# A change to a kernel

A Trainium2 kernel in Tile. Each change is traced through the code before it is run; then its result is given, and at the end why.

## The inputs

From the reference program:

~~~python
D_MODEL = 1024
BATCH = 1
SEQ = 256
DEPTH = 2
D_MIX = D_MODEL
HEAD_DIM = 64
A_HEADS = 6
A_DIM = A_HEADS * HEAD_DIM
IDX_HEADS = 4
IDX_DIM = 64
TOPK_MAX = 256
Q_BLOCK = 128
B_HEADS = 6
B_DK = 64
B_DV = 64
B_DIM = B_HEADS * B_DV
HGRN_CHUNK = 64
C_GROUPS = 4
C_DIM = D_MIX - A_DIM - B_DIM
C_GROUP_DIM = C_DIM // C_GROUPS
C_CHUNK = 128
ROPE_THETA = 10000.0
F_DENSE = 2816
N_EXPERTS = 8
TOP_K = 2
F_EXPERT = 3584
N_DENSE = (DEPTH + 1) // 2
N_MOE = DEPTH // 2
EPS = 1e-6
IN_WIDTHS = (A_DIM, HEAD_DIM, HEAD_DIM, IDX_HEADS * IDX_DIM, IDX_DIM, IDX_HEADS, B_HEADS * B_DK, B_HEADS * B_DK, B_HEADS * B_DV, B_HEADS * B_DV, 2 * C_DIM)
IN_DIM = sum(IN_WIDTHS)
kernel_name = "hybrid_dsa_hgrn2_gmlp_moe_block"
_drawn_inputs = setup_inputs
def setup_inputs(seed: int = 0) -> dict:
    key = jax.random.key(seed)
    ks = jax.random.split(key, 24)
    nrm = lambda k, shape, s: jax.random.normal(k, shape, jnp.float32) * s
    x = nrm(ks[0], (BATCH, SEQ, D_MODEL), 1.0)
    c = nrm(ks[1], (BATCH, D_MODEL), 1.0)
    offsets = jax.random.randint(ks[2], (BATCH, 1), 0, 4096, dtype=jnp.int32)
    positions = offsets + jnp.arange(SEQ, dtype=jnp.int32)[None, :]
    return {
        "x": x,
        "c": c,
        "positions": positions,
        "w_ada": nrm(ks[3], (DEPTH, D_MODEL, 6 * D_MODEL), 0.5 * D_MODEL ** -0.5),
        "b_ada": nrm(ks[4], (DEPTH, 6 * D_MODEL), 0.02),
        "g_norm_mix": 1.0 + nrm(ks[5], (DEPTH, D_MODEL), 0.02),
        "g_norm_ffn": 1.0 + nrm(ks[6], (DEPTH, D_MODEL), 0.02),
        "w_in": nrm(ks[7], (DEPTH, D_MODEL, IN_DIM), D_MODEL ** -0.5),
        "w_out": nrm(ks[8], (DEPTH, D_MIX, D_MODEL), D_MIX ** -0.5),
        "hgrn_lb_logits": nrm(ks[9], (DEPTH, B_HEADS * B_DK), 0.5),
        "hgrn_out_norm": 1.0 + nrm(ks[10], (DEPTH, B_DV), 0.02),
        "gmlp_vnorm_g": 1.0 + nrm(ks[11], (DEPTH, C_DIM), 0.02),
        "gmlp_vnorm_b": nrm(ks[12], (DEPTH, C_DIM), 0.02),
        "gmlp_w_s": nrm(ks[13], (DEPTH, C_GROUPS, C_CHUNK, C_CHUNK), C_CHUNK ** -0.5),
        "gmlp_b_s": 1.0 + nrm(ks[14], (DEPTH, C_GROUPS, C_CHUNK), 0.02),
        "ffn_w_gate": nrm(ks[15], (N_DENSE, D_MODEL, F_DENSE), D_MODEL ** -0.5),
        "ffn_w_up": nrm(ks[16], (N_DENSE, D_MODEL, F_DENSE), D_MODEL ** -0.5),
        "ffn_w_down": nrm(ks[17], (N_DENSE, F_DENSE, D_MODEL), F_DENSE ** -0.5),
        "moe_w_router": nrm(ks[18], (N_MOE, D_MODEL, N_EXPERTS), D_MODEL ** -0.5),
        "moe_w_gate": nrm(ks[19], (N_MOE, N_EXPERTS, D_MODEL, F_EXPERT), D_MODEL ** -0.5),
        "moe_w_up": nrm(ks[20], (N_MOE, N_EXPERTS, D_MODEL, F_EXPERT), D_MODEL ** -0.5),
        "moe_w_down": nrm(ks[21], (N_MOE, N_EXPERTS, F_EXPERT, D_MODEL), F_EXPERT ** -0.5),
        "g_final": 1.0 + nrm(ks[22], (D_MODEL,), 0.02),
    }
def setup_inputs(seed=0):
    import zlib
    import numpy as np
    out = dict(_drawn_inputs(seed))
    spreads = {}
    factors = {'g_norm_mix': 3.318,
     'g_norm_ffn': 3.084,
     'hgrn_out_norm': 7.275,
     'gmlp_vnorm_g': 8.0,
     'gmlp_vnorm_b': 23.982,
     'gmlp_b_s': 8.0,
     'g_final': 8.046}
    for name, (base, spread) in spreads.items():
        noise = np.random.default_rng([zlib.crc32(name.encode()), seed]).standard_normal(out[name].shape)
        drawn = base * np.exp(spread * noise) if base else spread * noise
        out[name] = __import__('jax').numpy.asarray(drawn.astype(out[name].dtype))
    for name, factor in factors.items():
        out[name] = (out[name] * factor).astype(out[name].dtype)
    return out
~~~

## The kernel

This version passes the check below. Parts that the changes do not touch are left out, as marked.

~~~python
import math
from contextlib import ExitStack
import concourse.bass as bass
import concourse.tile as tile
from concourse import mybir
from concourse._compat import with_exitstack
F32 = mybir.dt.float32
F32R = mybir.dt.float32r
BF16 = mybir.dt.bfloat16
I32 = mybir.dt.int32
U32 = mybir.dt.uint32
AF = mybir.ActivationFunctionType
OP = mybir.AluOpType
AX = mybir.AxisListType
PSUM = bass.MemoryType.PSUM
P = 128
S = 256
D = 1024
KC = D // P
NL = 2
F_DENSE = 2816
F_EXP = 3584
NE = 8
NTOP = 64
EPS = 1e-6
LEVELS = (64, 32, 16, 8, 4, 2, 1)
FINE = LEVELS[2:]
G_BF, G_BG, G_BQ, G_IQ, G_TB, G_AQ, G_CU, G_CV = range(8)
WARM = 4
GROUPS = "bf bg bq iq tb aq cu cv".split()
C_ID, C_TRI, C_ONE, C_IOTA = (P * i for i in range(4))
C_MEAN = 4 * P
C_I8 = C_MEAN + 1
C_HALF = C_I8 + NE
C_FRQ = C_HALF + 1
C_SGN = C_FRQ + 1
C_RHO = C_SGN + 1
C_W = C_RHO + NE
F_SW32, F_SW64, F_INV, F_TRIL = (P * i for i in range(4))
F_RST = 4 * P
F_BLK = F_RST + S
F_W = F_BLK + 2
NEG = -1.0e30
ORDER = ["bf bg bq iq ada ada tb ada aq cu cv ada", "bf iq bq tb aq cu bg cv"]
AHEAD = 3
ADA1 = 11
PRIORITY = {"hgrn": 60}
CYCLE = "raw hold late1 raw raw late2 raw sp0 sp1 sp2".split()
CAP = 96
TURNS = [7, 6, 0, 5, 1, 4, 2, 3]
PARTS = [(1, 64, 0), (2, 32, 64)]
NEXT = 4
SENT = -3.0e38
MAGIC = 12582912.0
TWO_PI_A = 6.28125
TWO_PI_B = 0.0019350051879882812
TWO_PI_C = 2.0 * math.pi - TWO_PI_A - TWO_PI_B
@with_exitstack
def trunk(ctx: ExitStack, tc: tile.TileContext, I, out):
    nc = tc.nc
    V, A, G, T = nc.vector, nc.scalar, nc.gpsimd, nc.tensor
    base = ctx.enter_context(tc.tile_pool(name="base", bufs=1))
    rawp = ctx.enter_context(tc.tile_pool(name="rawp", bufs=4))
    hold = ctx.enter_context(tc.tile_pool(name="hold", bufs=1))
    tiny = ctx.enter_context(tc.tile_pool(name="tiny", bufs=2))
    front = ctx.enter_context(ExitStack())
    wp = front.enter_context(tc.tile_pool(name="wp", bufs=4))
    fbase = front.enter_context(tc.tile_pool(name="fbase", bufs=1))
    fp = front.enter_context(tc.tile_pool(name="fp", bufs=1))
    sml = front.enter_context(tc.tile_pool(name="sml", bufs=2))
    ps = ctx.enter_context(tc.tile_pool(name="ps", bufs=1, space=PSUM))
    def ph(name, w=512):
        return ps.tile([P, 512], F32, tag="ph", name=name, bufs=2)[:, :w]
    def pt(name, w=512):
        return ps.tile([P, 512], F32, tag="pt", name=name, bufs=2)[:, :w]
    def pb(name, w=512):
        return ps.tile([P, 512], F32, tag="pb", name=name, bufs=3)[:, :w]
    def pc(name, w=512):
        return ps.tile([P, 512], F32, tag="pc", name=name, bufs=1)[:, :w]
    late1 = hold.tile([P, 4096], F32, tag="late1", name="late1")
    late2 = hold.tile([P, 4096], F32, tag="late2", name="late2")
    def three(t, i, n=3):
        return t[:, i * S:(i + n) * S].rearrange("p (a s) -> p a s", a=n)
# ... lines 84 to 87 left out
    R_ = three(late2, 0, 6)
# ... lines 89 to 91 left out
    def load_raw(src, name, cuts=1):
        n = 1
        for s in src.shape[1:]:
            n *= s
        t = rawp.tile([P, 4096], F32, tag="raw", name=name)
        v = t[:, :n]
        if len(src.shape) == 3:
            src = src.rearrange("p k n -> p (k n)")
        n //= cuts
        for i in range(cuts):
            nc.sync.dma_start(v[:, i * n:(i + 1) * n], src[:, i * n:(i + 1) * n])
        return v
    def late(ins):
        tc.keep_in_program_order(ins)
    def split(v, name, pin=False):
        n = v.shape[1]
        hi = wp.tile([P, 1024], F32R, tag="whi", name="h_" + name)[:, :n]
        lo = wp.tile([P, 1024], F32R, tag="wlo", name="l_" + name)[:, :n]
        A.copy(hi, v)
        x = V.tensor_tensor(lo, v, hi.bitcast(F32), op=OP.subtract)
        if pin:
            late(x)
        return hi, lo
    def mm3(o, a, b, first, last):
        T.matmul(o, a[0], b[0], start=first, stop=False)
        T.matmul(o, a[1], b[0], start=False, stop=False)
        T.matmul(o, a[0], b[1], start=False, stop=last)
    condb = fbase.tile([P, D], F32, name="condb")
    nc.sync.dma_start(condb, I["c"].to_broadcast([P, D]))
    bada = fbase.tile([P, NL, 48], F32, name="bada")
    A.dma_start(bada, I["b_ada"])
    gn = base.tile([P, 2 * NL + 1, KC], F32, name="gn")
    A.dma_start(gn, I["gn"])
    cst = base.tile([P, C_W], F32, name="cst")
    G.dma_start(cst, I["cst"])
    csf = fbase.tile([P, F_W], F32, name="csf")
    xT = base.tile([P, KC, S], F32, name="xT")
    A.dma_start(xT, I["xT"])
    posi = fp.tile([P, S], I32, tag="rz", name="posi", bufs=2)
    G.dma_start(posi, I["pos"].to_broadcast([P, S]))
    lbl = fbase.tile([P, NL, 3], F32, name="lbl")
    G.dma_start(lbl, I["lbl"])
    lmask = fbase.tile([P, len(FINE), 64], I32, name="lmask")
    gv = fbase.tile([P, NL, 2, 2], F32, name="gv")
    onorm = fbase.tile([P, NL], F32, name="onorm")
    wr = fbase.tile([P, KC, NE], F32, name="wr")
    ident = cst[:, C_ID:C_ID + P]
    ones = cst[:, C_ONE:C_ONE + P]
    iota = cst[:, C_IOTA:C_IOTA + P]
    def rsqrt(x, n, name, pool=tiny):
        a = pool.tile([P, n], F32, tag=f"rs_a{n}", name="rsa" + name)
        y = pool.tile([P, n], F32, tag=f"rs_y{n}", name="rsy" + name)
        V.tensor_scalar(a, x, EPS, None, op0=OP.add)
        G.tensor_tensor(y, a, cst[:, C_HALF:C_HALF + 1].to_broadcast([P, n]), op=OP.pow)
        return y
    A.activation(condb, condb, AF.Silu)
    mods = [[(base if l else fbase).tile([P, KC], F32, name=f"mod{l}_{i}") for i in range(6)] for l in range(NL)]
    def ada(l, j):
        w = load_raw(I["w_ada"][l, j], f"ada{l}_{j}", 4 if l == 0 and j < 4 else 1)
        i, c = j // 2, 4 * (j % 2)
        m = mods[l][i]
        for q in range(4):
            sc = w[:, q * D:(q + 1) * D]
            V.tensor_tensor_reduce(sc, sc, condb, scale=1.0, scalar=0.0,
                                   op0=OP.mult, op1=OP.add, accum_out=m[:, c + q:c + q + 1])
        V.tensor_tensor(m[:, c:c + 4], m[:, c:c + 4], bada[:, l, 4 * j:4 * j + 4], op=OP.add)
    def ada_steps(l, j):
# ... lines 159 to 162 left out
        for q in range(4):
            sc = w[:, q * D:(q + 1) * D]
            x = V.tensor_tensor_reduce(sc, sc, condb, scale=1.0, scalar=0.0,
                                       op0=OP.mult, op1=OP.add, accum_out=m[:, c + q:c + q + 1])
            late(x)
            if q < 3:
                yield
        V.tensor_tensor(m[:, c:c + 4], m[:, c:c + 4], bada[:, l, 4 * j:4 * j + 4], op=OP.add)
    def mod(l, i):
        return mods[l][i]
    class Norm:
        def __init__(self, name, bank=pc, tmp=None, direct=False):
            self.name, self.n, self.bank, self.route, self.direct = name, 0, bank, None, direct
            self.tmp = tmp or (lambda k: sml.tile([P, S], F32, tag="sq", name=f"sq{name}{k}", bufs=2))
        def mean(self, v, first, last):
            for t in range(2):
                T.matmul(self.acc[:, t:t + 1], v[:, t * P:(t + 1) * P], cst[:, C_MEAN:C_MEAN + 1],
                         start=first and t == 0, stop=last, skip_group_check=True)
        def square(self, k):
# ... lines 182 to 184 left out
            if first and not self.direct:
                s_ = self.sum = sml.tile([P, S], F32, tag="sqs", name="sqs" + self.name, bufs=1)
            else:
                s_ = self.tmp(k)
            A.activation(s_, xT[:, k], AF.Square)
            if self.direct:
                self.mean(s_, first, last)
# ... lines 192 to 199 left out
            self.n += 1
        def rsqrt(self):
            return rsqrt(self.acc[:, 0:2], 2, self.name)
        def factor(self):
            y = self.rsqrt()
            rb = pb("rb" + self.name, S)
            for t in range(2):
                T.matmul(rb[:, t * P:(t + 1) * P], y[:, t:t + 1].to_broadcast([P, P]), ident, start=True, stop=True)
            return rb
    def norm_mod(norm, gain, sc, sh, name):
        rb = norm.factor()
        tc.no_sync_barrier()
        am = sml.tile([P, KC], F32, tag="am", name="am" + name)
        V.scalar_tensor_tensor(am, sc, 1.0, gain, op0=OP.add, op1=OP.mult)
        both = hold.tile([P, 2, KC, S], F32R, tag="hold", name="h" + name)
        hi, lo = both[:, 0], both[:, 1]
        for k in range(KC):
            v = R_[:, k] if k < 6 else fp.tile([P, S], F32, tag="score", name=f"nv{name}{k}", bufs=2)
            V.scalar_tensor_tensor(v, xT[:, k], am[:, k:k + 1], rb, op0=OP.mult, op1=OP.mult)
            A.activation(hi[:, k], v, AF.Identity, bias=sh[:, k:k + 1])
            V.scalar_tensor_tensor(lo[:, k], v, sh[:, k:k + 1], hi[:, k].bitcast(F32),
                                   op0=OP.add, op1=OP.subtract)
        return hi, lo
    def rope_tables():
        ct = cos_
        st = fp.tile([P, S], F32, name="sinT")
        ang = sml.tile([P, S], F32, tag="sq", name="ang", bufs=2)
        n = sml.tile([P, S], F32, tag="sq", name="angn", bufs=2)
# ... lines 228 to 230 left out
        V.tensor_scalar(n, n, MAGIC, None, op0=OP.subtract)
# ... lines 232 to 235 left out
        V.tensor_scalar(st, st, cst[:, C_SGN:C_SGN + 1], None, op0=OP.mult)
        A.activation(ct, ang, AF.Sin, scale=0.5)
        V.tensor_tensor(ct, ct, ct, op=OP.mult)
        V.tensor_scalar(ct, ct, -2.0, 1.0, op0=OP.mult, op1=OP.add)
        return ct, st
    lbs = fbase.tile([P, NL, 2, 3], F32, name="lbs")
    def lower_bounds():
        e = sml.tile([P, NL, 3], F32, tag="lbe", name="lbe")
        m = sml.tile([P, 3], F32, tag="lbm", name="lbm")
# ... lines 245 to 252 left out
        c1 = sml.tile([P, 3], F32, tag="lbc", name="lbc")
# ... lines 254 to 260 left out
    def tick(n=1):
        for _ in range(n):
            for g in list(side):
                with tc.high_priority(offset=PRIORITY.get(g.__name__, 0)):
                    done = next(g, g) is g
                if done:
                    side.remove(g)
    def drain():
        while side:
            tick()
    early = {}
    def first_piece(w, ncol, name):
        early[name] = split(w[:, :D // ncol * ncol], f"{name}0")
    def pieces(w, ncol, name):
        kk = D // ncol
        for k in range(KC):
            if k % kk == 0:
                if k:
                    tick()
                piece = early.pop(name, None) or split(w[:, k * ncol:min(k + kk, KC) * ncol], f"{name}{k}")
            yield tuple(x[:, (k % kk) * ncol:(k % kk + 1) * ncol] for x in piece)
        tick()
# ... lines 283 to 301 left out
    def proj_tok(w, h, ncol, name, put):
        os = [pb(f"{name}p{t}", ncol) for t in range(2)]
        for k, wk in enumerate(pieces(w, ncol, name)):
            for t, o in enumerate(os):
                mm3(o, tuple(x[:, k, t * P:(t + 1) * P] for x in h), wk, k == 0, k == KC - 1)
        for t, o in enumerate(os):
            put(t, o)
    def gmlp_bias(l, gbs, gw):
        G.tensor_tensor(gw, gw, csf[:, F_TRIL:F_TRIL + P].unsqueeze(1).to_broadcast([P, 4, P]), op=OP.mult)
        yield
        o = pc(f"gs{l}", S)
        for g in range(4):
            T.matmul(o[64 * (g % 2):64 * (g % 2) + 64, P * (g // 2):P * (g // 2) + P], ones[:, :64], gw[:, g],
                     start=True, stop=True)
        for c in range(2):
            V.scalar_tensor_tensor(gbs[:, c], o[:, c * P:(c + 1) * P], gv[:, l, 1, c:c + 1], gbs[:, c],
                                   op0=OP.mult, op1=OP.add)
    def gmlp(l, uT, vt, gbs, gw):
        bn = sml.tile([P, 2, 6], F32, tag="bn", name=f"bn{l}")
        mv = sml.tile([P, 2, 2], F32, tag="mv", name=f"mv{l}")
# ... lines 322 to 330 left out
        for g2 in range(2):
# ... lines 332 to 337 left out
            m = fp.tile([P, S], F32, tag="rz", name=f"gx{l}_{g2}", bufs=2)
# ... lines 339 to 343 left out
    def hgrn(l, qz, kkT, lf, at, vtok, sg, done):
# ... lines 345 to 360 left out
        V.tensor_tensor(bk, b, bk, op=OP.subtract)
        def factors(w):
            nb = 768 // (2 * w)
            X = hx_[LEVELS.index(w) % 2]
            Z = fp.tile([P, 3, 2, 2, 64], F32, tag=("sig", "hZ")[LEVELS.index(w) % 2], name=f"hZ{l}_{w}")
            v4 = lambda t: t.rearrange("p a (n h w) -> p (a n) h w", h=2, w=w)
            b4, x4 = v4(b), v4(X)
            ref = b4[:, :, 0, w - 1:w].to_broadcast([P, nb, w])
            V.tensor_tensor(x4[:, :, 0], ref, v4(bk)[:, :, 0], op=OP.subtract)
            V.tensor_tensor(x4[:, :, 1], b4[:, :, 1], ref, op=OP.subtract)
            A.activation(X, X, AF.Exp)
            mult_z(Z, X, w)
            return X, Z
        def mult_z(Z, X, w):
            for e in range(2):
                V.tensor_tensor(Z[:, :, :, e].rearrange("p a t (n w) -> p a t n w", w=w),
                                X.rearrange("p a (t n h w) -> p a t n h w", t=2, h=2, w=w)[:, :, :, :, 1],
                                qz[:, :, e].rearrange("p a (t n h w) -> p a t n h w", t=2, h=2, w=w)[:, :, :, :, 1],
                                op=OP.mult)
        def products(w, XZ):
            X, Z = XZ
# ... lines 382 to 397 left out
        XZ = None
        for li, w in enumerate(LEVELS):
# ... lines 400 to 402 left out
            XZ = nx
# ... lines 404 to 409 left out
        Z = fp.tile([P, 3, 2, P], F32, tag="hZ", name=f"hZ{l}_x")
        V.tensor_tensor(Z, n[:, :, P:].unsqueeze(2).to_broadcast([P, 3, 2, P]), qz[:, :, :, P:], op=OP.mult)
        yield
        ax = fp.tile([P, 3, 2, P], F32, tag="kkT", name=f"ax{l}")
# ... lines 414 to 425 left out
        for hp in range(3):
# ... lines 427 to 434 left out
            sq = sml.tile([P, S], F32, tag="sq", name=f"hsq{l}_{hp}", bufs=2)
# ... lines 436 to 449 left out
    def topk(l, R, kB, iws, bias):
        scores = {}
        for t in (1, 0):
            n = (t + 1) * P
            tq = slice(t * P, t * P + P)
            rel = fp.tile([P, 4, S], F32, tag="pT", name=f"rel{l}_{t}")[:, :, :n]
# ... lines 456 to 474 left out
        def round_(t, r):
            m8 = sml.tile([P, 8], F32, tag=f"m8{t}", name=f"m8_{l}{t}{r}")
            V.max(m8, scores[t])
            V.match_replace(scores[t], m8, scores[t], SENT)
        def close(t):
            sc = scores[t]
            V.tensor_scalar(sc, sc, -2.0e38, NEG, op0=OP.is_gt, op1=OP.mult)
            tq = slice(t * P, t * P + P)
            V.tensor_tensor(sc[:, tq], sc[:, tq], csf[:, F_INV:F_INV + P], op=OP.add)
            chosen.add((l, t))
# ... lines 485 to 491 left out
    def attend(l, t, R, kB, vtok, bias, oa):
# ... lines 493 to 498 left out
        else:
            both = fp.tile([P, 2, 6, P], F32, tag="pT", name=f"at{l}_{t}")
            lg, pT = both[:, 0], both[:, 1:2]
        mx = sml.tile([P, 6], F32, tag="mx", name=f"mx{l}_{t}")
        sm = sml.tile([P, 6], F32, tag="sm", name=f"sm{l}_{t}")
# ... lines 504 to 520 left out
        if t:
            pT = fp.tile([P, 2, 6, P], F32, tag="pT", name=f"pT{l}_{t}")
# ... lines 523 to 538 left out
    def w_in(l, g):
        return load_raw(I[f"w_in{g}"][l], f"win{l}_{g}")
    def ahead(l):
        gs = [n for n in ORDER[l].split() if n != "ada"][:AHEAD]
        for n in gs:
            win[l, GROUPS.index(n)] = w_in(l, GROUPS.index(n))
        first_piece(win[l, GROUPS.index(gs[0])], 384, f"{gs[0]}{l}")
    def mixers(l, h, adas, norm, nxt):
        vt = fp.tile([P, 2, S], F32, tag="vt", name=f"vt{l}")
        uT = fp.tile([P, 2, S], F32, tag="uT", name=f"uT{l}")
        gbs = fp.tile([P, 2, P], F32, tag="gbs", name=f"gbs{l}")
# ... lines 550 to 552 left out
        gw = fp.tile([P, 4, P], F32, tag="gw", name=f"gw{l}")
        G.dma_start(gw, I["gw"][l])
        side.append(gmlp_bias(l, gbs, gw))
        def W(g):
            return win.pop((l, g), None) or w_in(l, g)
        sig = fp.tile([P, 3, S], F32, tag="sig", name=f"sig{l}")
        kkT = fp.tile([P, 3, S], F32, tag="kkT", name=f"kkT{l}")
        if l == 0:
            neg = hb_
        sg = fp.tile([P, 3, S], F32, tag="sg", name=f"sg{l}")
# ... lines 563 to 565 left out
        at = fp.tile([P, 2, 6, P], F32, tag="at", name=f"at{l}")
        R = R_
        kB = kB_
        vb = vb_
        avt = fp.tile([P, 2, 64], F32, tag="avt", name=f"avt{l}")
        iws = sml.tile([P, 2, 4], F32, tag="iws", name=f"iws{l}")
        bias = [fp.tile([P, S], F32, tag="score", name=f"sc{l}_{t}", bufs=2) for t in range(2)]
# ... lines 573 to 575 left out
        def more():
            if adas:
                ada(l, adas.pop(0))
        def put_bf(c, o):
            lb, om = lbs[:, l, 0, c:c + 1], lbs[:, l, 1, c:c + 1]
            A.activation(sig[:, c], o, AF.Sigmoid)
            A.activation(kkT[:, c], o, AF.Sigmoid, scale=-1.0)
            if l == 0:
                V.tensor_scalar(neg[:, c], o, 41.4465316, 0.0, op0=OP.add, op1=OP.min)
            A.activation(sig[:, c], sig[:, c], AF.Identity, scale=om, bias=lb)
            V.tensor_scalar(sig[:, c], sig[:, c], 1.0e-18, None, op0=OP.max)
            V.tensor_scalar(kkT[:, c], kkT[:, c], om, 1.0e-18, op0=OP.mult, op1=OP.max)
        def rope(c, o):
            z = fp.tile([P, S], F32, tag="rz", name=f"rz{l}_{c}", bufs=2)
            A.copy(z, o)
            sw = pt(f"rsw{l}_{c}", S)
            T.matmul(sw, csf[:, F_SW32:F_SW32 + P], z, start=True, stop=True)
            G.tensor_tensor(z, z, ct, op=OP.mult)
            V.tensor_tensor(R[:, c], sw, st, op=OP.mult)
            G.tensor_tensor(R[:, c], z, R[:, c], op=OP.add)
        def put_tok(t, o):
            A.copy(vb[:, t], o[:, :384])
            V.tensor_copy(avt[:, t], o[:, 384:448])
            V.tensor_scalar(iws[:, t], o[:, 448:452], 0.0625, None, op0=OP.mult)
        def put_q(c, o):
            for e in range(2):
                rows = slice(64 * e, 64 * e + 64)
                A.copy(qz[rows, c, e], o[rows])
        def do_bf():
            proj_feat(W(G_BF), h, 384, f"bf{l}", put_bf, l == 1)
        def do_bg():
            proj_feat(W(G_BG), h, 384, f"bg{l}", lambda c, o: A.activation(sg[:, c], o, AF.Silu))
            gated.add(("gate", l))
        def do_bq():
            A.preload_act_table_set("natural_log_exp_and_others")
            A.activation(sig, sig, AF.Ln)
            if l == 0:
                V.tensor_tensor(sig, sig, neg, op=OP.add)
            proj_feat(W(G_BQ), h, 384, f"bq{l}", put_q)
            side.append(hgrn(l, qz, kkT, sig, at, vb, sg, obs.append))
        def do_iq():
            proj_feat(W(G_IQ), h, 384, f"iq{l}", lambda c, o: rope(3 + c, o))
            o = pt(f"ksw{l}", S)
            T.matmul(o, csf[:, F_SW64:F_SW64 + P], R[:, 5], start=True, stop=True)
            A.copy(kB, o)
        def do_tb():
            proj_tok(W(G_TB), h, 452, f"tb{l}", put_tok)
            gated.add(("tok", l))
            side.append(topk(l, R, kB, iws, bias))
        def do_aq():
            proj_feat(W(G_AQ), h, 384, f"aq{l}", rope)
            oa = fp.tile([P, 3, S], F32, tag="oa", name=f"oa{l}")
            oas.append(oa)
            for t in (0, 1):
                side.append(attend(l, t, R, kB, avt, bias, oa))
        def do_cu():
            proj_feat(W(G_CU), h, 256, f"cu{l}", lambda c, o: A.activation(uT[:, c], o, AF.Gelu))
        def do_cv():
            proj_tok(W(G_CV), h, 256, f"cv{l}", lambda t, o: A.activation(vt[:, t], o, AF.Gelu))
            side.append(gmlp(l, uT, vt, gbs, gw))
# ... lines 636 to 645 left out
        def parts(ks, src, tags):
            p = [fp.tile([P, len(ks), S], F32R, tag=t, name=f"m{t}{l}") for t in tags]
            A.copy(p[0], src)
            V.tensor_tensor(p[1], src, p[0].bitcast(F32), op=OP.subtract)
            for i, k in enumerate(ks):
                mix[k] = tuple(x[:, i] for x in p)
        turns = (((3, 4, 5), lambda: obs[0], ("at", "kkT"), lambda: obs),
                 ((6, 7), lambda: uT, ("gw", "vt"), lambda: ("mlp", l) in gated))
        def out_steps(turns):
            for ks, src, tags, ready in turns:
                while not ready():
                    yield
                parts(ks, src(), tags)
                for k in ks:
                    accumulate(l, acc, mix[k], w, k)
                    yield
# ... lines 662 to 686 left out
    def accumulate(l, acc, mix, w, k):
        i = (3, 4, 5, 6, 7).index(k)
        x = split(w[i // 4][:, (i % 4) * D:(i % 4 + 1) * D], f"wok{k}", True)
        l_first = not acc
        if l_first:
            acc.extend(bank(f"wo{l}_{i}") for i, bank in enumerate((pb, pb, pb, pc)))
        for m in range(KC):
            o = acc[m % 4][:, (m // 4) * S:(m // 4) * S + S]
            sl = slice(m * P, m * P + P)
            T.matmul(o, x[0][:, sl], mix[0], start=l_first and m < 4, stop=False, skip_group_check=True)
            T.matmul(o, x[1][:, sl], mix[0], start=False, stop=False, skip_group_check=True)
            T.matmul(o, x[0][:, sl], mix[1], start=False, stop=False, skip_group_check=True)
    def add_gated(k, o, gate):
        V.scalar_tensor_tensor(xT[:, k], o, gate[:, k:k + 1], xT[:, k], op0=OP.mult, op1=OP.add)
    ffn = {}
    def w_ffn(f):
        ffn[f] = load_raw(I["ffn"][f], f"ffn{f}")
        if f == 0:
            early["f0_0"] = split(ffn[f][:, :D], "f0_0")
    def dense_ffn(h, gate, adas, norm, nxt):
        acc = [(ph, ph, pt, pt)[i](f"fa{i}") for i in range(4)]
        nf = F_DENSE // P
        def up(f):
# ... lines 710 to 728 left out
            a = fp.tile([P, S], F32, tag="rz", name=f"fact{f}", bufs=2)
            A.activation(a, pp[0], AF.Silu)
            V.tensor_tensor(a, a, pp[1], op=OP.mult)
            ah = fp.tile([P, S], F32R, tag="score", name=f"fah{f}", bufs=2)
            al = sml.tile([P, S], F32R, tag="sq", name=f"fal{f}", bufs=2)
# ... lines 734 to 736 left out
        def down(f, w, ah, al):
            dn = split(w[:, 2 * D:3 * D], f"f{f}_2")
            for m in range(KC):
                o = acc[m % 4][:, (m // 4) * S:(m // 4) * S + S]
                sl = slice(m * P, m * P + P)
                first = f == 0 and m < 4
                T.matmul(o, dn[0][:, sl], ah, start=first, stop=False, skip_group_check=True)
                T.matmul(o, dn[1][:, sl], ah, start=False, stop=False, skip_group_check=True)
                T.matmul(o, dn[0][:, sl], al, start=False, stop=f == nf - 1, skip_group_check=True)
# ... lines 746 to 760 left out
    def to_tokens(k):
        f, q = divmod(k, 4)
        if k == 0:
            rt["v"] = [fp.tile([P, 6, S], F32, tag="pT", name="xg0"), fp.tile([P, 2, S], F32, tag="oa", name="xg1")]
            rt["tok"] = {}
        if q == 0:
            for t in range(2):
                rt["tok"][f, t] = ((ph, pt), (pt, pb))[f][t](f"ht{t}{f}")
        v = rt["v"][k // 6][:, k % 6]
        A.activation(v, xT[:, k], AF.Copy, scale=rt["am"][:, k:k + 1])
        for t in range(2):
            T.transpose(rt["tok"][f, t][:, q * P:(q + 1) * P], v[:, t * P:(t + 1) * P], ident)
    def first_moe(norm):
        am = rt["am"] = base.tile([P, KC], F32, name="amr")
        V.scalar_tensor_tensor(am, mod(1, 4), 1.0, gn[:, 3], op0=OP.add, op1=OP.mult)
        o = pt("rsh", NE)
        v = fbase.tile([P, KC, NE], F32, name="rshk")
        V.tensor_tensor(v, wr, mod(1, 3).unsqueeze(2).to_broadcast([P, KC, NE]), op=OP.mult)
        u = fbase.tile([P, NE], F32, name="rshs")
        V.tensor_reduce(u, v.rearrange("p k e -> p e k"), axis=AX.X, op=OP.add)
        T.matmul(o, ones, u, start=True, stop=True)
        sh = rt["shift"] = base.tile([P, NE], F32, name="rshift")
        V.tensor_copy(sh, o)
        norm.route = sml.tile([P, KC, NE], F32, name="rw", bufs=1)
        V.tensor_tensor(norm.route, wr, am.unsqueeze(2).to_broadcast([P, KC, NE]), op=OP.mult)
    def ahead_moe():
        early["w"] = load_raw(I["mg"][0, 0], "mg0_0")
    def moe(norm):
        NB = F_EXP // 512
        mst = ctx.enter_context(ExitStack())
        mp = mst.enter_context(tc.tile_pool(name="mp", bufs=1, reuse_waits="tile"))
        loads = []
        def load(src, name, cuts=1):
            tag = CYCLE[len(loads) % len(CYCLE)]
            loads.append(name)
            pool = rawp if tag == "raw" else mp if tag[:2] == "sp" else hold
            t = pool.tile([P, 4096], F32, tag=tag, name=name)
            if len(src.shape) == 3:
                src = src.rearrange("p k n -> p (k n)")
            n = 4096 // cuts
            for i in range(cuts):
                nc.sync.dma_start(t[:, i * n:(i + 1) * n], src[:, i * n:(i + 1) * n])
            return t
        weights, turn = {}, [0]
        last = [(NE - 1, NB - 1, n) for n in "gud"] + [(NE - 1, NB - 2, "d")]
        def block(e, fb, n):
            if (e, fb, n) in weights:
                return weights.pop((e, fb, n))
            src = I["m" + n]
            src = src[bass.ds(turn[e], 1), fb].rearrange("e p k n -> (e p) k n") if e else src[0, fb]
            return load(src, f"m{n}{e}_{fb}", 4 if (e, fb, n) in last else 1)
# ... lines 812 to 815 left out
        g5m = mp.tile([P, 512], F32, name="g5m")
        g5x = mp.tile([P, S], F32, name="g5x")
        grow = mp.tile([P, D], F32, name="grow")
        nc.sync.dma_start(grow, I["grow"].to_broadcast([P, D]))
        xtok = mp.tile([P, 2, D], F32, name="xtok")
        def rows(o, col, order, w, held=False):
            n = len(order)
            for j in range(n):
                k = order[j] * w // P
                ps_ = slice(j * P // n, (j + 1) * P // n)
                for i in range(w // P):
                    x = T.matmul(o[ps_, i * P:(i + 1) * P], col[:, k:k + 1].to_broadcast([P, P // n]), ident,
                                 start=True, stop=True, skip_group_check=True)
                    if held:
                        late(x)
                    k += 1
# ... lines 832 to 836 left out
        for _ in range(WARM):
            T.matmul(g5b[:, S:S + P], ident, ident, start=True, stop=True)
        y = norm.rsqrt()
        lgs = mp.tile([P, 2, NE], F32, name="lgs")
        for t in range(2):
# ... lines 842 to 844 left out
        def select(at, e, n, name):
            s = mp.tile([P, 2, P], F32, tag="sel", name="sel" + name, bufs=2)[:, :, :n]
            for t in range(2):
                V.tensor_scalar(s[:, t], iota[:, :n], at[:, t, e:e + 1], None, op0=OP.is_equal)
            return s
        mask = mp.tile([P, 2, NE], F32, name="mask")
        gate = mp.tile([P, 2, NE], F32, name="gate")
        m8 = mp.tile([P, 2, 8], F32, name="rm8")
        ix = mp.tile([P, 2, 8], U32, name="rix")
        ixf = mp.tile([P, 2, 2], F32, name="rixf")
        wt = mp.tile([P, 2, 2], F32, name="rwt")
        oh = mp.tile([P, 2, NE], F32, name="roh")
        both = mp.tile([P, 2, NE], F32, name="rboth")
# ... lines 858 to 865 left out
        V.tensor_tensor(both, mask, oh, op=OP.add)
# ... lines 867 to 871 left out
        posm = mp.tile([P, 2, NE], F32, name="posm")
        V.tensor_scalar(posm, both, -4096.0, 4096.0, op0=OP.mult, op1=OP.add)
        ht = mp.tile([P, 2, D], F32, name="ht")
        for f in range(2):
            for t in range(2):
                o, sl = rt["tok"][f, t], slice(512 * f, 512 * f + 512)
                if f == 0 or t == 0:
                    A.activation(ht[:, t, sl], o, AF.Copy, scale=y[:, t:t + 1])
                else:
                    V.tensor_scalar(ht[:, t, sl], o, y[:, t:t + 1], None, op0=OP.mult)
        A.copy(g5m, g5)
        A.copy(g5x, g5b[:, :S])
        V.tensor_tensor(posm, posm, pos[:, 0:2], op=OP.add)
        first = select(posm, 0, CAP, "e0")
        more = []
        per = mp.tile([P, 2, 2, NE], F32, name="per")
        many = mp.tile([P, NE], F32, name="many")
        room = mp.tile([P, S], F32, tag="ract", name="perm", bufs=2)
        perm = room[:, :NE * NE].rearrange("p (j e) -> p j e", j=NE)
        pv = room[:, 2 * NE * NE:].rearrange("p (a j e) -> p a j e", a=2, j=NE)
        ints = mp.tile([P, 2 * NE + 1], I32, name="ints")
        def flat(x, i):
            return x.unsqueeze(i).to_broadcast([P, NE, NE])
        def by_turn(out, x):
            V.tensor_tensor(pv, perm.unsqueeze(1).to_broadcast([P, 2, NE, NE]),
                            x.unsqueeze(2).to_broadcast([P, 2, NE, NE]), op=OP.mult)
            V.tensor_reduce(out, pv, axis=AX.X, op=OP.add)
        def turns():
            key, rank = (room[:, (NE + i) * NE:(NE + i + 1) * NE] for i in range(2))
            two = room[:, (NE + 2) * NE:(NE + 4) * NE].rearrange("p (a e) -> p a e", a=2)
            V.scalar_tensor_tensor(key, many, 8.0, i8, op0=OP.mult, op1=OP.subtract)
            V.memset(key[:, 0:1], -1.0e6)
# ... lines 904 to 920 left out
        def registers():
            SP, PE = mybir.EngineType.SP, mybir.EngineType.PE
            for e in range(NE):
                more.append(nc.values_load(ints[0:1, e:e + 1], engines=[PE],
                                           skip_runtime_bounds_check_because="it is only compared"))
                if e:
                    turn.append(nc.values_load(ints[0:1, NE + e:NE + e + 1], engines=[SP], min_val=0, max_val=NE - 1,
                                               skip_runtime_bounds_check_because="it is the number of an expert"))
            more.append(nc.values_load(ints[0:1, 2 * NE:], skip_runtime_bounds_check_because="it is only compared"))
        def row_steps():
            def tokens(t):
                for f in range(2):
                    o = (pc, ph)[f](f"xt{t}{f}")
                    for q in range(4):
                        T.transpose(o[:, q * P:(q + 1) * P], xT[:, 4 * f + q, t * P:(t + 1) * P], ident)
                    (A.copy, V.tensor_copy)[f](xtok[:, t, f * 512:f * 512 + 512], o)
            return [lambda: tokens(0), lambda: tokens(1)]
        def gather4(s, f, name, bank=pc):
            n = s.shape[2]
            o = bank(f"ga{name}_{f}", 4 * n)
            for q in range(4):
                k = 4 * f + q
                for t in range(2):
                    T.matmul(o[:, q * n:(q + 1) * n], ht[:, t, k * P:(k + 1) * P], s[:, t], start=t == 0, stop=t == 1)
            return o.rearrange("p (k s) -> p k s", k=4)
        def gated_sel(at, gate, e, parts, name):
            s = xT[:, 4 + (name[0] == "1")].rearrange("p (t n) -> p t n", t=2)
            for t in range(2):
                c = 0
                for r, n, first in parts:
                    v, i = s[:, t, c:c + r * n], iota[:, first:first + n]
                    if r > 1:
                        v = v.rearrange("p (r n) -> p r n", r=r)
                        i = i.unsqueeze(1).to_broadcast([P, r, n])
                    V.tensor_scalar(v, i, at[:, t, e:e + 1], gate[:, t, e:e + 1], op0=OP.is_equal, op1=OP.mult)
                    c += r * n
            return s
        def scatter_mat(ss, name):
            o = pc("sm" + name, len(ss) * S)
            for i, s in enumerate(ss):
                for t in range(2):
                    T.transpose(o[:, i * S + t * P:i * S + (t + 1) * P], s[:, t], ident)
            o = o.rearrange("p (a s) -> p a s", a=len(ss))
            if name[0] == "o":
                g = xT[:, 6:7]
                A.copy(g, o)
                return g
            g = mp.tile([P, 2, S], F32R, tag="scate", name="scat" + name)
            w = mp.tile([P, 2], F32, tag="slotw", name="slotw" + name, bufs=2)
# ... lines 970 to 972 left out
        def add_tok(t, f, o):
            x = xtok[:, t, f * 512:f * 512 + 512]
            V.tensor_tensor(x, x, o, op=OP.add)
        def scatter(ys, g, t, name):
            for f in range(2):
                o = (pc, ph)[f](f"sc{name}{t}{f}")
                for i in range(2):
                    T.matmul(o, g[:, f, t * P:t * P + P], ys[i][:, f], start=i == 0, stop=i == 1)
                add_tok(t, f, o)
        sels, hgs = {}, {}
        def gather_steps(e):
            def start():
                sels[e] = select(per[:, 0], e, CAP, f"e{e}") if e else first
                hgs[e] = mp.tile([P, KC, CAP], F32, tag="hg", name=f"hg{e}", bufs=2)
            def half(f):
                o = gather4(sels[e], f, f"e{e}", (pc, ph)[f])
                for q in range(4):
                    k = 4 * f + q
                    sh = mod(1, 3)[:, k:k + 1]
                    if q % 2:
                        V.tensor_scalar(hgs[e][:, k], o[:, q], sh, None, op0=OP.add)
                    else:
                        A.activation(hgs[e][:, k], o[:, q], AF.Identity, bias=sh)
            return [start, lambda: half(0), lambda: half(1)]
        def half(w, hg, name, bank):
            o = bank("p" + name, S)
            for k in range(KC):
                for j in range(2):
                    T.matmul(o[64 * j:64 * j + 64], hg[:, k, :64], w[:, k * 512 + j * S:k * 512 + j * S + S],
                             start=k == 0, stop=k == KC - 1, skip_group_check=True)
            return o
        px, dx = pb("px", S), pb("dx", S)
        def rest(wg, wu, hg):
            for k in range(KC):
                for j in range(4):
                    w = (wu, wg)[j // 2]
                    c = k * 512 + (j % 2) * S
                    T.matmul(px[32 * j:32 * j + 32], hg[:, k, 64:CAP], w[:, c:c + S],
                             start=k == 0, stop=k == KC - 1, skip_group_check=True)
        def act(pg, pu, name):
            a = mp.tile([P, S], F32, tag="mact", name="a" + name, bufs=2)
            A.activation(a, pg, AF.Silu)
            V.tensor_tensor(a, a, pu, op=OP.mult)
            return a
        def act_rest(name):
            o = px
            a = mp.tile([P, S], F32, tag="ract", name="ar" + name, bufs=2)[:64]
            A.activation(a, o[64:], AF.Silu)
            V.tensor_tensor(a, a, o[:64], op=OP.mult)
            return a
        def act_t(a, ar, name):
            n = S if ar is None else S + P
            o = pt("t" + name, n)
            if a is not None:
                for c in range(2):
                    T.transpose(o[:, c * P:(c + 1) * P], a[:, c * P:(c + 1) * P], ident)
            if ar is not None:
                for c in range(2):
                    T.transpose(o[:, S + c * 64:S + c * 64 + 64], ar[:, c * P:(c + 1) * P], ident[:64, :64])
            at = mp.tile([P, 384], F32, tag="at", name="at" + name, bufs=2)
            r = slice(0 if a is not None else S, n)
            A.copy(at[:, r], o[:, r])
            return at
        def down(w, fb, at, dn):
            for i in range(4):
                j, c = divmod(i, 2)
                for f in range(2):
                    T.matmul(dn[64 * f:64 * f + 64], at[:, c * P + j * 64:c * P + j * 64 + 64],
                             w[:, i * D + f * 512:i * D + f * 512 + 512], start=fb == 0 and i == 0,
                             stop=fb == NB - 1 and i == 3, skip_group_check=True)
        def down_rest(w, fb, at):
            for i in range(4):
                j, c = divmod(i, 2)
                for q in range(4):
                    T.matmul(dx[32 * q:32 * q + 32], at[:, S + c * 64 + j * 32:S + c * 64 + j * 32 + 32],
                             w[:, i * D + (q + 2) % 4 * S:i * D + (q + 2) % 4 * S + S], start=fb == 0 and i == 0,
                             stop=fb == NB - 1 and i == 3, skip_group_check=True)
        ys = xT[:, 0:4].rearrange("p k s -> p (k s)").rearrange("p (f c) -> p f c", f=2)
        def finish(dn, w):
            hi, lo = (mp.tile([P, 2, 512], F32R, tag="ys" + n, name="ys" + n) for n in "hl")
            for f in range(2):
                r = slice(64 * f, 64 * f + 64)
                V.scalar_tensor_tensor(ys[r, f], dn[r], w[r, f:f + 1], g5m[r], op0=OP.mult, op1=OP.mult)
                for i in range(2):
                    r = slice(64 - 64 * f + 32 * i, 96 - 64 * f + 32 * i)
                    V.scalar_tensor_tensor(ys[r, f, i * S:i * S + S], dx[r], w[r, f:f + 1], g5x[r], op0=OP.mult,
                                           op1=OP.mult)
                A.copy(hi[:, f], ys[:, f])
            for f in range(2):
                V.tensor_tensor(lo[:, f], ys[:, f], hi[:, f].bitcast(F32), op=OP.subtract)
            return hi, lo
        for step in gather_steps(0):
            step()
# ... lines 1066 to 1075 left out
        todo = []
        at = dn = None
        if True:
            for b in range(NE * NB + 1):
                (e, fb), (pe, pf) = divmod(b, NB), divmod(b - 1, NB)
                end = b == NE * NB
                a = None
                if b == 2:
                    for f in range(2):
                        G.memset(ys[64 - 64 * f:128 - 64 * f, f], 0.0)
                if not end:
                    if b == 1:
                        todo += row_steps()
# ... lines 1089 to 1092 left out
                    pg = half(wg, hg, f"g{e}_{fb}", ph)
                    pu = half(wu, hg, f"u{e}_{fb}", pt)
                    a = act(pg, pu, f"{e}_{fb}")
                    if not b:
                        registers()
                if b:
                    if pf == 0:
                        dn = pb(f"dn{pe}")
                    wd = block(pe, pf, "d")
                    down(wd, pf, at, dn)
                    if fb == NEXT:
                        sm = scatter_mat([gated_sel(per[:, 0], per[:, 1], e, p, f"{i}{e}") for i, p in enumerate((PARTS, PARTS[::-1]))], f"e{e}")
                for _ in range(2 if b < NB else 1):
                    if todo:
                        todo.pop(0)()
                at = act_t(a, ar if b else None, f"{b}")
                if not fb or end:
                    if b:
                        with tc.If(more[pe] > 64):
                            down_rest(wd, pf, at)
                    if not end:
                        with tc.If(more[e] > 64):
                            rest(wg, wu, hg)
                else:
                    with tc.If(more[e] > 64):
                        rest(wg, wu, hg)
                        down_rest(wd, pf, at)
                if not end:
                    ar = act_rest(f"{e}_{fb}")
                if b and pf == NB - 1 and not end:
                    y = finish(dn, sm[1])
                    todo = [lambda t=t, y=y, sm=sm[0], n=pe: scatter(y, sm, t, f"e{n}") for t in range(2)] + todo
        order.__exit__(None, None, None)
        rv = more[-1]
        with tc.If(rv > CAP):
            overflow(CAP, select, gather4, gated_sel, scatter_mat, add_tok, rows, posm, gate, mp)
            with tc.If(rv > CAP + P):
                overflow(CAP + P, select, gather4, gated_sel, scatter_mat, add_tok, rows, posm, gate, mp)
        y = finish(dn, sm[1])
        ss = mp.tile([P, 2], F32, name="ss")
        fo = rawp.tile([P, 4096], F32, tag="raw", name="fo")
        for t in range(2):
            scatter(y, sm[0], t, f"e{NE - 1}")
            x, o = xtok[:, t], fo[:, t * D:(t + 1) * D]
            A.activation(o, x, AF.Square, scale=1.0 / 32, accum_out=ss[:, t:t + 1])
            r = rsqrt(ss[:, t:t + 1], 1, f"fin{t}", mp)
            for f in range(2):
                sl = slice(f * 512, f * 512 + 512)
                V.scalar_tensor_tensor(o[:, sl], x[:, sl], r, grow[:, sl], op0=OP.mult, op1=OP.mult)
                nc.sync.dma_start(out[t, :, sl], o[:, sl])
        mst.close()
    def overflow(first, select, gather4, gated_sel, scatter_mat, add_tok, rows, posm, gate, mp):
        pm = mp.tile([P, 2, NE], F32, tag="pmo", name=f"pmo{first}")
        room = mp.tile([P, 4096], F32, tag="sp0", name=f"room{first}")
        V.tensor_scalar(pm, posm, float(-first), None, op0=OP.add)
        g5, hg, y = (room[:, i * D:(i + 1) * D] for i in range(3))
        hg = hg.rearrange("p (k s) -> p k s", k=KC)
        a, at = (room[:, 3 * D + i * 512:3 * D + i * 512 + 512] for i in range(2))
        for f in range(2):
            o = ph(f"g5o{first}_{f}")
            rows(o, mod(1, 5)[:, 4 * f:4 * f + 4], (0,), 512)
            A.copy(g5[:, f * 512:f * 512 + 512], o)
        for e in range(NE):
            n = f"o{first}_{e}"
            s = select(pm, e, P, n)
            for f in range(2):
                o = gather4(s, f, n)
                for q in range(4):
                    k = 4 * f + q
                    A.activation(hg[:, k], o[:, q], AF.Identity, bias=mod(1, 3)[:, k:k + 1])
            sm = scatter_mat([gated_sel(pm, gate, e, [(1, P, 0)], n)], n)
            dn = [bank("dn" + n) for bank in (ph, pt)]
            for fb in range(F_EXP // 512):
                name = f"{n}_{fb}"
                v = []
                for m, src, bank in (("g", I["mg"], ph), ("u", I["mu"], pt)):
                    w = load_raw(src[e, fb], f"m{m}{name}")
                    o = bank(f"p{m}{name}")
                    for k in range(KC):
                        T.matmul(o, hg[:, k], w[:, k * 512:(k + 1) * 512], start=k == 0, stop=k == KC - 1)
                    v.append(o)
                A.activation(a, v[0], AF.Silu)
                V.tensor_tensor(a, a, v[1], op=OP.mult)
                o = pc("t" + name)
                for c in range(4):
                    T.transpose(o[:, c * P:(c + 1) * P], a[:, c * P:(c + 1) * P], ident)
                A.copy(at, o)
                w = load_raw(I["md"][e, fb], f"md{name}")
                for c in range(4):
                    for f in range(2):
                        T.matmul(dn[f], at[:, c * P:(c + 1) * P], w[:, c * D + f * 512:c * D + f * 512 + 512],
                                 start=fb == 0 and c == 0, stop=fb == F_EXP // 512 - 1 and c == 3)
            for f in range(2):
                sl = slice(f * 512, f * 512 + 512)
                V.tensor_tensor(y[:, sl], dn[f], g5[:, sl], op=OP.mult)
            for t in range(2):
                for f in range(2):
                    o = pc(f"sc{n}{t}{f}")
                    T.matmul(o, sm[:, 0, t * P:(t + 1) * P], y[:, f * 512:f * 512 + 512], start=True, stop=True)
                    add_tok(t, f, o)
    ropet["t"] = rope_tables()
# ... lines 1194 to 1202 left out
    for t, n in ((csf, "csf"), (lmask, "lmask"), (gv, "gv"), (onorm, "onorm"), (wr, "wr")):
        nc.sync.dma_start(t, I[n])
    for l in range(NL):
        h = norm_mod(norm, gn[:, l], mod(l, 1), mod(l, 0), f"m{l}")
# ... lines 1207 to 1240 left out
        same = i[:, None] // (2 * w) == t[None] // (2 * w)
        m[:, li] = same & (i[:, None] % (2 * w) < w)
    return c, f, m
def layout(x, c, positions, w_ada, b_ada, g_norm_mix, g_norm_ffn, w_in, w_out, hgrn_lb_logits, hgrn_out_norm,
# ... lines 1245 to 1256 left out
    a["gn"] = ac(g.reshape(2 * NL + 1, KC, P).transpose(2, 0, 1))
    a["grow"] = ac(g_final.reshape(1, D))
    a["lbl"] = ac(hgrn_lb_logits.reshape(NL, 3, P).transpose(2, 0, 1))
    a["onorm"] = ac(np.concatenate([hgrn_out_norm, hgrn_out_norm], 1).T)
# ... lines 1261 to 1280 left out
def kernel(**inputs):
# ... lines 1282 to 1287 left out
    args = {k: nc.dram_tensor(f"in_{k}_dram", v.shape, mybir.dt.from_np(v.dtype), kind="ExternalInput").ap()
            for k, v in arrays.items()}
    out = nc.dram_tensor("out_0_dram", (2, P, D), F32, kind="ExternalOutput").ap()
    with _tile.TileContext(nc, schedule_with_timeline_sim=True) as tc:
        trunk(tc, args, out)
    r = _run(nc, [{f"in_{k}_dram": v for k, v in arrays.items()}], core_ids=[0])
# ... lines 1294 to 1296 left out
~~~

## The check

Each version is built for the chip and then run in the instruction-level simulator with its race detector on. The run must end, and the outputs must be finite and agree with the reference within bounds. A version can fail by a data race, a semaphore race, a deadlock, NaN or inf, wrong values, a read of memory that it has not written, or a refusal by the build. The simulator fills memory that was never written with NaN and refuses most reads of bytes that still belong to an earlier tile. Tile gives a tile its slot at its first write; tiles of one tag take their slots in the order in which the code first writes them, while other ready work may be reordered; a deadlock over slots is found when the kernel is built.

## Change 1, to the kernel above

~~~diff
--- before.py
+++ after.py
@@ -27,6 +27,7 @@
 FINE = LEVELS[2:]
 G_BF, G_BG, G_BQ, G_IQ, G_TB, G_AQ, G_CU, G_CV = range(8)
 WARM = 4
+WARM_END = 6
 GROUPS = "bf bg bq iq tb aq cu cv".split()
 C_ID, C_TRI, C_ONE, C_IOTA = (P * i for i in range(4))
 C_MEAN = 4 * P
@@ -1048,8 +1049,8 @@
                              w[:, i * D + (q + 2) % 4 * S:i * D + (q + 2) % 4 * S + S], start=fb == 0 and i == 0,
                              stop=fb == NB - 1 and i == 3, skip_group_check=True)
         ys = xT[:, 0:4].rearrange("p k s -> p (k s)").rearrange("p (f c) -> p f c", f=2)
-        def finish(dn, w):
-            hi, lo = (mp.tile([P, 2, 512], F32R, tag="ys" + n, name="ys" + n) for n in "hl")
+        def finish(dn, w, room=None):
+            hi, lo = room or (mp.tile([P, 2, 512], F32R, tag="ys" + n, name="ys" + n) for n in "hl")
             for f in range(2):
                 r = slice(64 * f, 64 * f + 64)
                 V.scalar_tensor_tensor(ys[r, f], dn[r], w[r, f:f + 1], g5m[r], op0=OP.mult, op1=OP.mult)
@@ -1123,23 +1124,30 @@
                     y = finish(dn, sm[1])
                     todo = [lambda t=t, y=y, sm=sm[0], n=pe: scatter(y, sm, t, f"e{n}") for t in range(2)] + todo
         order.__exit__(None, None, None)
+        split_, ss = [mp.tile([P, 2, 512], F32R, tag="ys" + n, name="ysl" + n) for n in "hl"], mp.tile([P, 2], F32, name="ss")
+        fo = mp.tile([P, 4096], F32, tag="sp1", name="fo")
+        def end(name):
+            idle = pt("idle" + name, P)
+            for _ in range(WARM_END):
+                T.matmul(idle, ident, ident, start=True, stop=True)
+            y = finish(dn, sm[1], split_)
+            for t in range(2):
+                scatter(y, sm[0], t, f"e{name}")
+                x, o = xtok[:, t], fo[:, t * D:(t + 1) * D]
+                A.activation(o, x, AF.Square, scale=1.0 / 32, accum_out=ss[:, t:t + 1])
+                r = rsqrt(ss[:, t:t + 1], 1, f"{name}{t}", mp)
+                for f in range(2):
+                    sl = slice(f * 512, f * 512 + 512)
+                    V.scalar_tensor_tensor(o[:, sl], x[:, sl], r, grow[:, sl], op0=OP.mult, op1=OP.mult)
+                    nc.sync.dma_start(out[t, :, sl], o[:, sl])
         rv = more[-1]
+        with tc.If(rv < CAP + 1):
+            end("fin")
         with tc.If(rv > CAP):
             overflow(CAP, select, gather4, gated_sel, scatter_mat, add_tok, rows, posm, gate, mp)
             with tc.If(rv > CAP + P):
                 overflow(CAP + P, select, gather4, gated_sel, scatter_mat, add_tok, rows, posm, gate, mp)
-        y = finish(dn, sm[1])
-        ss = mp.tile([P, 2], F32, name="ss")
-        fo = rawp.tile([P, 4096], F32, tag="raw", name="fo")
-        for t in range(2):
-            scatter(y, sm[0], t, f"e{NE - 1}")
-            x, o = xtok[:, t], fo[:, t * D:(t + 1) * D]
-            A.activation(o, x, AF.Square, scale=1.0 / 32, accum_out=ss[:, t:t + 1])
-            r = rsqrt(ss[:, t:t + 1], 1, f"fin{t}", mp)
-            for f in range(2):
-                sl = slice(f * 512, f * 512 + 512)
-                V.scalar_tensor_tensor(o[:, sl], x[:, sl], r, grow[:, sl], op0=OP.mult, op1=OP.mult)
-                nc.sync.dma_start(out[t, :, sl], o[:, sl])
+            end("ovf")
         mst.close()
     def overflow(first, select, gather4, gated_sel, scatter_mat, add_tok, rows, posm, gate, mp):
         pm = mp.tile([P, 2, NE], F32, tag="pmo", name=f"pmo{first}")
~~~

### Trace

1. The hunks in order.
 - `WARM_END = 6`: a new constant, a count of matmuls.
 - `finish(dn, w, room=None)`: the `ysh`/`ysl` pair may be handed in instead of allocated.
 - After `order.__exit__`: `split_` (tags `ysh`, `ysl`), `ss` (own tag) and `fo` (tag `sp1`, formerly `raw`) are made ahead of the branches.
 - `def end(name)`: six matmuls into a `pt` bank, then the old tail: finish, scatter, Square, rsqrt, scaling, four output DMAs.
 - `tc.If(rv < CAP + 1)` holds `end("fin")`. `tc.If(rv > CAP)` holds the overflows and `end("ovf")`. The unconditional tail goes.

2. Does exactly one tail run? CAP is 96, so the tests are `rv < 97` and `rv > 96`, and `rv` is loaded from the I32 tile `ints`. At 96 only the first branch is taken; at 97 only the second. At 225, beyond 96+128=224, the inner If also runs, and `end("ovf")` stands at the outer If's indentation, after the inner one. Every value of `rv` writes `out[t, :, sl]` for t=0,1 and f=0,1, once each.

3. Python names. `end` was the boolean `end = b == NE * NB` of the loop, and it is rebound by `def end` after the loop. Does a queued closure read the boolean later? The queued lambdas capture `t, y, sm, n` or call `tokens` or `half`; none uses `end`. Inside `end`, `y`, `x`, `o`, `r`, `sl` are locals, while `dn`, `sm`, `xtok`, `grow` and `out` come from enclosing scopes. `dn` is last set at pf==0 of pe=7 (b=50), and `sm` at fb==NEXT of e=7 (b=53), so both belong to expert 7. `hi, lo = room or (...)` unpacks a two-element list, which is truthy. Tile names are `yslh`, `ysll`, `ss`, `fo`, `idlefin`, `idleovf`, and the scatter names become `scefin00` and `sceovf00`; none repeats an earlier printed name such as `ysh` or `ysl`.

4. Can the `ysh`/`ysl` slots be free at the first write? Each tag has one buffer. The previous owner is expert 6's pair from b=49 ((b-1)=48 gives pe=6, pf=6). Its last readers are the two `scatter` lambdas placed at the front of `todo`. From b=50 `todo.pop(0)()` runs twice a block, so both scatters are traced at b=50. The first new write is `A.copy(hi[:, f], ys[:, f])` in the first If, traced after them. No old reader waits for a new tile, so no cycle exists.

5. `fo` in `sp1`. The tag already holds `[P, 4096]` F32, so the size is the same and no bytes are added. `CYCLE` has ten entries with `sp1` at index 8; with about 168 loads (7 blocks x 8 experts x 3), the last `sp1` load is about index 158 and is consumed by a matmul before the loop ends. Could another `sp1` tile be requested while `fo` lives? `overflow` uses `tag="sp0"` for `room` and `load_raw` for weights, hence `raw`. Neither asks for `sp1`. Holding `fo` from the first If into the second therefore starves nothing, and the four raw buffers are left to the overflow loads.

6. A tile first written in the first If and then again in the second: suppose the first branch is skipped, so that waits placed there never execute. Can `fo` or `split_` in the second branch overwrite bytes still being read? For `hi`: the writer is A after V's `ys`, which reads `dn`, completed by expert 7's last matmuls on TensorE. The last old readers of `ysh` are earlier matmuls on the same queue, and the Trainium skill's TensorE page says matmuls start and complete in program order. So the data chain through `dn` already covers them. `fo` is first written by A's Square of `xtok`, after `add_tok`, which follows `scatter` matmuls, which come later on TensorE than every reader of the old `sp1` weights. That chain stands inside whichever branch runs.

7. Are values read in the tail written in either branch? `ys = xT[:, 0:4]`: at b==2 the other halves are zeroed with `G.memset`, and `finish` rewrites rows per f, including `ys[r, f, i*S:i*S+S]` from `dx`. In the overflow branch `gated_sel` with a name beginning `o` writes `xT[:, 4]`, and `scatter_mat` writes `xT[:, 6:7]`; columns 0 to 3 stay. `overflow` writes `y`, `hg`, `g5` inside `room`, and `sm` there is local. `dn` and `dx` sit in `pb`, which overflow never uses (`ph`, `pt`, `pc`). `ss[:, t:t+1]` is written by `accum_out` before `rsqrt` reads it, and `o` is fully written by Square over 1024 columns before V rewrites halves. Nothing in the tail reads an unwritten tile.

8. The six matmuls. `idle = pt("idle"+name, P)` is `[128, 128]` F32, 512 bytes of a 2 KiB bank; `T.matmul(idle, ident, ident, start=True, stop=True)` uses the 128x128 identity already used with `g5b`. Each starts afresh, so no accumulation matters and nothing reads the result. Does the clear of the written bits hit an open group? The clear covers the bank holding the output; `pt` has two buffers of whole banks, and live `dn`, `dx`, `px` are in `pb`. In the first If the latest `pt` tile is `t56`, copied by A in `act_t`. In the second, the last overflow expert's `dn[1]` in `pt` is read by `V.tensor_tensor(y[:, sl], dn[f], ...)`, and the other buffer by the `v[1]` multiply; both readers precede `end("ovf")`. One bank is needed and two can become free.

9. Engines inside a branch. `end` adds GpSimd work through `G.tensor_tensor(y, a, ..., op=OP.pow)`, which `overflow` did not have. Is `rv` on that engine? It is `more[-1]`, loaded by `nc.values_load(ints[0:1, 2 * NE:], ...)` without an `engines` list, unlike the PE-only and SP-only loads above. The operands `a`, `y`, `cst` are SBUF, so GpSimd touches no PSUM. The form `rv < n` is an ordinary condition of the conditional block. SP's output DMAs in a branch are issued on the same queue as the `load_raw` DMAs in overflow, and `fo` feeds them after V's writes.

10. Removed waits. The former tail followed the overflow, so `xtok` adds by overflow preceded the last `scatter`. In the new second branch the same order is written, so `V.tensor_tensor(x, x, o)` on `xtok` remains in V's sequence before the last Square. In the common branch no overflow add exists. The two branches both touch `fo` and `out`, but they are mutually exclusive by step 2. The tiny `rs_a1`/`rs_y1` tiles come from `mp` per call, each read within the same t iteration (`r` by two V operations), so the second t reuses a slot whose readers are already traced.

11. Unprinted lines 1066-1075 and 1089-1092 are not altered by the diff. The riskiest new access is `fo` and `split_` living across two conditional blocks; it is closed by the chain from `dn` and the scatter matmuls to A's first writes, and by the absence of any `sp1` or `ys` request in `overflow`. No fault was reached. What remains open is how the builder accepts tiles first written inside one branch and used in another. The forecast is a pass.

Verdict before the run: it passes the check (chance of passing: 80 in 100).

### Result

The version passed the check. It also gave the right result on a Trainium2 chip.

## Why change 1 passed

A near version deadlocked:

~~~text
DeadlockException: Deadlock detected!
Tile selo96_3_13642 (needed by I-13643, InstTensorScalarPtr from kernel.py::849) is waiting for a slot of tag 'sel' of pool 'mp' (bufs=2); all of that tag's slots are held by selo96_1_12980, selo96_2_13311.
Tile puo96_0_1_12739 (needed by I-12740, InstMatmult from kernel.py::1180) is waiting for a slot of tag 'pt' of pool 'ps' (bufs=2); all of that tag's slots are held by dno96_0_12685, idle_12581.
Tile mdo96_0_2_12796 (needed by I-12797, InstDMACopy from kernel.py::103) is waiting for a slot of tag 'raw' of pool 'rawp' (bufs=4); all of that tag's slots are held by fo_12580, mdo96_0_1_12756, muo96_0_1_12737, muo96_0_2_12777.
[cut]
~~~

From that version to this one:

~~~diff
--- before.py
+++ after.py
@@ -1126,7 +1126,7 @@
         order.__exit__(None, None, None)
         split_, ss = [mp.tile([P, 2, 512], F32R, tag="ys" + n, name="ysl" + n) for n in "hl"], mp.tile([P, 2], F32, name="ss")
-        fo = rawp.tile([P, 4096], F32, tag="raw", name="fo")
-        idle = pt("idle", P)
+        fo = mp.tile([P, 4096], F32, tag="sp1", name="fo")
         def end(name):
+            idle = pt("idle" + name, P)
             for _ in range(WARM_END):
                 T.matmul(idle, ident, ident, start=True, stop=True)
~~~

The case turns on tiles that live from the first `If` to the second. A tile used by both calls of `end` keeps its slot throughout `overflow`, so its tag must not be one that `overflow` needs in full. This comes from the code's `bufs` counts and the message.

`overflow` needs both `pt` slots. `dn` takes one `ph` and one `pt` bank, held from the first block's down matmuls until the `V.tensor_tensor(y[:, sl], dn[f], ...)` after the `fb` loop. Each block also needs a `pt` bank for its up projection.

The near version made one `idle = pt("idle", P)` outside `end`. The message shows the result: `puo96_0_1` finds both `pt` slots held by `dno96_0` and `idle_12581`. Block 0 passed because `dn` had no slot yet. The waits for `raw` and `sel` likely follow from this stall.

This version writes `idle = pt("idle" + name, P)` inside `end`, so `idlefin` is finished before `overflow` and `idleovf` begins after it.

`fo` does still span both branches, but in `sp1`, which `overflow` never requests; it takes `sp0` and `raw`. In the near version `fo_12580` held one of four `raw` slots. Whether that alone would deadlock was not run.

The trace in hindsight. One step is partly false. Step 4 says that `todo.pop(0)()` runs twice a block from b=50, but the loop is `range(2 if b < NB else 1)` and NB is 7, so it runs once: expert 6's two scatters are traced at b=50 and b=51. Both still come before the first `If`, so the step's conclusion holds.

Step 5 decided most: it asked whether another tile of `fo`'s tag is requested while `fo` lives, and the tags in `overflow` close that. Step 8 counted the `pt` buffers and placed `dn[1]` and `v[1]` there, but never said that an `idle` shared by both calls would hold a bank during `overflow`; the separate tiles `idlefin` and `idleovf`, which step 3 lists, are what avoids it. So the `pt` risk was closed without being named, and step 11 ranked `fo` and `split_` above it.

The doubt in step 11 about "tiles first written inside one branch and used in another" is settled for this build: it accepts them. Lines 1066-1075 and 1089-1092 stay unseen; the change leaves them alone.

To carry over. When a tail is duplicated into two conditional blocks around other work, list each tile that both copies share and check that the work between them can run with that tag's remaining slots, counting its long-lived accumulators; a scratch tile made inside each copy holds nothing in between.
